# A change to a kernel

A Trainium2 kernel in raw Bass. Each change is traced through the code before it is run; then its result is given, and at the end why.

## The inputs

From the reference program:

~~~python
D_MODEL = 1024
BATCH = 1
SEQ = 2048
DEPTH = 1
HEAD_DIM = 64
MIX_WIDTH = D_MODEL
ATTN_WIDTH = MIX_WIDTH // 2
ATTN_Q_HEADS = ATTN_WIDTH // HEAD_DIM
ATTN_KV_HEADS = 2
KV_WIDTH = ATTN_KV_HEADS * HEAD_DIM
WINDOW = 128
ATTN_BLOCK = 128
RWKV_WIDTH = MIX_WIDTH // 4
RWKV_HEADS = RWKV_WIDTH // HEAD_DIM
DECAY_LORA = 64
ICLR_LORA = 64
RWKV_LN_EPS = 64e-5
GLA_VAL_WIDTH = MIX_WIDTH // 4
GLA_HEADS = 4
GLA_VAL_DIM = GLA_VAL_WIDTH // GLA_HEADS
GLA_KEY_WIDTH = GLA_VAL_WIDTH // 2
GLA_KEY_DIM = GLA_KEY_WIDTH // GLA_HEADS
GLA_GATE_LORA = 16
GLA_GATE_NORMALIZER = 16.0
GLA_CHUNK = 64
IN_SPLITS = (ATTN_WIDTH, KV_WIDTH, KV_WIDTH, ATTN_WIDTH,
             3 * RWKV_WIDTH, RWKV_WIDTH,
             GLA_KEY_WIDTH, GLA_KEY_WIDTH, GLA_VAL_WIDTH, GLA_VAL_WIDTH)
IN_WIDTH = 2 * ATTN_WIDTH + 2 * KV_WIDTH + 4 * RWKV_WIDTH + 2 * GLA_KEY_WIDTH + 2 * GLA_VAL_WIDTH
NORM_EPS = 1e-6
CHUNK = 64
Q_BLOCK = 128
EPS = 1e-6
N_HEADS_A = 8
N_KV_A = 2
N_IDX_HEADS = 8
def setup_inputs(seed=0):
    out = dict(first_inputs(seed))
    for name, value in second_inputs(seed + 1).items():
        if name != "x":
            out[name + "_2"] = value
    return out
def setup_inputs(seed=0):
    import zlib
    import numpy as np
    out = dict(_drawn_inputs(seed))
    spreads = {}
    factors = {'norm_post': 3.296,
     'attn_sinks': 8.0,
     'rwkv_mu_w': 8.0,
     'rwkv_mu_a': 2.94,
     'rwkv_w1': 3.865,
     'rwkv_w2': 3.975,
     'rwkv_a0': 6.757,
     'rwkv_k_k': 8.0,
     'rwkv_k_a': 4.717,
     'rwkv_ln_w': 5.855,
     'rwkv_ln_b': 8.0,
     'gla_gk_b': 5.833,
     'gla_norm_w': 5.874,
     'norm_g_2': 6.221,
     'merge_bias_2': 8.0,
     'q_norm_g_2': 8.0,
     'k_norm_g_2': 8.0}
    for name, (base, spread) in spreads.items():
        noise = np.random.default_rng([zlib.crc32(name.encode()), seed]).standard_normal(out[name].shape)
        drawn = base * np.exp(spread * noise) if base else spread * noise
        out[name] = __import__('jax').numpy.asarray(drawn.astype(out[name].dtype))
    for name, factor in factors.items():
        out[name] = (out[name] * factor).astype(out[name].dtype)
    return out
~~~

## The kernel

This version passes the check below. Parts that the changes do not touch are left out, as marked.

~~~python
import concourse.bass as bass
from concourse import mybir
from contextlib import ExitStack
import itertools
import numpy as np
F32 = mybir.dt.float32
I32 = mybir.dt.int32
U32 = mybir.dt.uint32
ALU = mybir.AluOpType
ACT = mybir.ActivationFunctionType
AX = mybir.AxisListType
P = 128
# ... lines 13 to 15 left out
TILES = SEQ // P
HEAD = 64
# ... lines 18 to 61 left out
def spread(ap, shape):
    return ap.broadcast_to(shape)
# ... lines 64 to 75 left out
    for which, quarter in ((0, 0.25), (1, 0.0)):
# ... lines 77 to 89 left out
def first_projections(nc, A, arena, w_rest, tables, stage1, keep, const, ahead):
    scale_ch, shift_ch = keep["scale_ch"], keep["shift_ch"]
    ident = const["ident"]
    with ExitStack() as ctx:
        sb = lambda n, s: ctx.enter_context(nc.sbuf_tensor("p1_" + n, s, F32))
        S = Signals(nc, "p1")
        B = [ctx.enter_context(nc.psum_tensor(f"p1_bank{i}", [P, 512], F32)) for i in range(8)]
# ... lines 97 to 107 left out
        flat = lambda ap: ap.rearrange("p a b -> p (a b)")
# ... lines 109 to 127 left out
        place = lambda c: moved[c] if c in moved else c + GK1 if c >= C_GQ else c
# ... lines 129 to 233 left out
                ch.link(nc.gpsimd.tensor_scalar(less, ahead["rows"][:, 1, :], -1.0, 1.0, ALU.mult, ALU.add))
# ... lines 235 to 545 left out
L_K, L_V, L_TOKV, L_SG, L_END = 0, 128, 256, 512, 768
# ... lines 547 to 549 left out
def mixers(nc, A, stage1, x1, arena, arena_loaded, x_early, keep, const, ahead, x, x1_stored):
    ident = const["ident"]
    with ExitStack() as ctx:
        sb = lambda n, s: ctx.enter_context(nc.sbuf_tensor("b1_" + n, s, F32))
        S = Signals(nc, "b1")
        banks8 = ctx.enter_context(nc.psum_tensor("b1_banks", [P, 8, 512], F32))
        RING, (ZB, XYB, STATE, OUT) = [banks8[:, i, :] for i in range(4)], [banks8[:, i, :] for i in range(4, 8)]
        rows, ahead_rows = sb("rows", [P, 3, R_W]), ahead["rows"]
# ... lines 558 to 567 left out
        late = sb("late", [P, 3, L_END])
# ... lines 569 to 572 left out
        pT = sb("pT", [P, 4, 4, P])
        am, nm, den = sb("am", [P, A_HEADS]), sb("nm", [P, A_HEADS]), sb("den", [P, A_HEADS])
# ... lines 575 to 592 left out
        flat = lambda ap: ap.rearrange("p a b -> p (a b)")
        rows_of = lambda t: slice(t * P, (t + 1) * P)
# ... lines 595 to 619 left out
        with nc.Block() as block:
# ... lines 621 to 678 left out
            def _(pool):
# ... lines 680 to 688 left out
                def key(n):
                    T = Staged(n)
# ... lines 691 to 696 left out
                def bonus_terms(n):
                    T = Staged(n)
# ... lines 699 to 702 left out
                def level_distances(n):
                    T = Staged(n)
# ... lines 705 to 729 left out
                def rwkv_terms(n):
                    T = Staged(n)
# ... lines 732 to 797 left out
            def _(pe):
# ... lines 799 to 925 left out
                def scores(n, pair_at):
                    T = Staged(n)
# ... lines 928 to 952 left out
                def gla_round(n, turn):
                    T = Staged(n)
# ... lines 955 to 958 left out
                    for l in range(4 * turn, 4 * turn + 4):
                        for h in range(G_HEADS):
                            r = slice(32 * h, 32 * h + 32)
                            keys, queries = (T.gkT[r, :], T.gqT[r, :]) if l == 0 else (gkl[r, l - 1, :], gql[r, l - 1, :])
# ... lines 963 to 968 left out
                def gla_out(n):
                    T = Staged(n)
# ... lines 971 to 979 left out
                def dense(n, piece):
                    half = piece // 4
                    if piece == 0:
                        pe.wait_ge(S["att_gated"], n + 1)
                        if n == 0:
                            pe.wait_ge(S["wout_loaded"], 16 * (KD // 2 + 1))
                    if piece % 4 == 0:
                        from_one(pe, S["r_taken"], 2 * n + half)
                    if piece == 2:
                        pe.wait_ge(S["yt1_taken"], n + 1)
                    for k in range(2 * (piece % 4), 2 * (piece % 4) + 2):
                        part = ys[:, n % 3, k * P:(k + 1) * P] if k < 4 else yT[:, k - 4, :]
                        last = mm(OUT[:, :], part, wout[:, k, half * 512:(half + 1) * 512], start=(k == 0), stop=(k == KD - 1))
                    if piece % 4 == 3:
                        last.then_inc(S["out_done"], 1)
# ... lines 995 to 1069 left out
            def _(act):
# ... lines 1071 to 1093 left out
                def level_exps(n):
                    T = Staged(n)
# ... lines 1096 to 1113 left out
                def exponentials(n, g):
                    act.wait_ge(S["max_ready"], n + 1)
                    first = 0 if n else P
# ... lines 1117 to 1120 left out
                def probabilities(n, j):
                    if j == 0:
                        act.wait_ge(S["den_ready"], n + 1)
                    first = 0 if n else P
# ... lines 1125 to 1128 left out
                def turned_probs(n, j):
                    act.wait_ge(S[f"prob{j}_done"], n + 1)
                    from_one(act, S["attT_done"], n)
                    first = 0 if n else 1
# ... lines 1133 to 1145 left out
                def gla_blocks(n):
                    act.wait_ge(S["gla1_part"], n + 1)
                    src = banks8[:, 0:4, :]
# ... lines 1149 to 1214 left out
            def _(dve):
# ... lines 1216 to 1219 left out
                def key_squares(n):
                    T = Staged(n)
# ... lines 1222 to 1250 left out
                def scaled_levels(n):
                    T = Staged(n)
# ... lines 1253 to 1257 left out
                def take_grams(n):
# ... lines 1259 to 1263 left out
                    for j in range(2):
                        dst = Gs[:, n % 2].rearrange("p k (q j) w t -> p k q j (w t)", j=2)[:, :, :, j]
# ... lines 1266 to 1302 left out
                def biased(n, pair_at):
# ... lines 1304 to 1310 left out
                    first = 0 if n else P
# ... lines 1312 to 1341 left out
                def turned_probs(n, j):
                    dve.wait_ge(S[f"prob{j}_done"], n + 1)
                    from_one(dve, S["attT_done"], n)
                    first = 0 if n else 1
                    part = lambda ap: ap[:, :, first:, :]
                    v.tensor_copy(part(pT[:, j, :, :].rearrange("p (e x) t -> p e x t", x=2)), part(bank_of(f"prob{j}", n).rearrange("p (e x t) -> p e x t", x=2, t=P))).then_inc(S[f"prob{j}_taken"], 1)
                def denominators(n):
                    dve.wait_ge(S["sink_exp"], n + 1)
                    ch.link(tt(den[:, :], den[:, :], am[:, :], ALU.add))
                    v.reciprocal(den[:, :], den[:, :]).then_inc(S["den_ready"], 1)
# ... lines 1352 to 1382 left out
                def out_sum(n):
                    dve.wait_ge(S["r_taken"], 2 * n + 2)
                    dve.wait_ge(S["out_rstd"], n + 1)
                    dve.wait_ge(S["x_loaded"], 16 * (n + 1))
                    stt(x[:, :], r[:, :], osum[:, 2:3], x[:, :], ALU.mult, ALU.add).then_inc(S["x1_ready"], 1)
# ... lines 1388 to 1456 left out
A2_HEADS, A2_KV = 8, 2
# ... lines 1458 to 1465 left out
T_QT, T_QI, T_W, T_ZA, T_BT, T_G, T_KT = 0, 512, 768, 768, 1280, 1792, 3840
# ... lines 1467 to 1476 left out
PAIRS = TILES // 2
# ... lines 1478 to 1493 left out
    return sum(len(s.units) for s in SLOTS[:j])
# ... lines 1495 to 1507 left out
def plan():
    dense = [("D", n, s / 2) for n in range(TILES) for s in range(12)] + [("D", TILES, s / 2) for s in range(0, 6, 2)]
# ... lines 1510 to 1512 left out
    order, at, pe, act, dve, done = [], 0, 0.0, 0.0, 0.0, (-1, 0)
    for step in dense:
        order.append(step)
        kind, n, s = step
        if kind == "D":
            pe, done = pe + 3.6, (n, s)
# ... lines 1519 to 1553 left out
def projections(nc, A, x1, arena, head_loaded, x_early, rest, stage, hTd, chosen, combined, KT, VC, tables, early, const, spare_rows, first_at, pr, x1_stored, gates_stored):
    ident = const["ident"]
    with ExitStack() as ctx:
        sb = lambda n, s: ctx.enter_context(nc.sbuf_tensor("p2_" + n, s, F32))
        S = Signals(nc, "p2")
        B = [ctx.enter_context(nc.psum_tensor(f"p2_bank{i}", [P, 512], F32)) for i in range(8)]
        FRONT, RING = B[0:4], B[4:8]
# ... lines 1561 to 1585 left out
        flat = lambda ap: ap.rearrange("p a b -> p (a b)")
        rows_of = lambda t: slice(t * P, (t + 1) * P)
# ... lines 1588 to 1599 left out
        with nc.Block() as block:
            @block.sync
            def _(sp):
# ... lines 1603 to 1625 left out
                def fetch_piece(e):
# ... lines 1627 to 1630 left out
                    load = lambda dst, src: sp.dma_start(dst, src).then_inc(S["piece_loaded"], 16)
# ... lines 1632 to 1763 left out
            def _(pe):
# ... lines 1765 to 1793 left out
                def turn_qk(n):
                    pe.wait_ge(S["qk_ready"], n + 1)
                    bank = bank_for("q_turn", n)
                    turned = flat(qk[:, :, :])
# ... lines 1798 to 1814 left out
                def loaded(name, n):
# ... lines 1816 to 1849 left out
                for kind, n, s in PLAN:
# ... lines 1851 to 1869 left out
                    if kind == "X":
# ... lines 1871 to 1875 left out
                        for q, head, kb in slot.units[s]:
                            at, width = blocks(slot.a)[kb]
                            rows = slice(32 * q, 32 * q + 32)
# ... lines 1879 to 1881 left out
            def _(act):
# ... lines 1883 to 1908 left out
                load = lambda dst, src: act.dma_start(dst, src).then_inc(S["early_loaded"], 16)
# ... lines 1910 to 1916 left out
                for kind, n, s in PLAN:
                    if kind == "D" and s == 0:
                        if n > 0:
                            act.wait_ge(S["zb_done"], n)
                            from_one(act, S["mix_taken"], n - 1)
                            f(flat(zb[:, :, :]), bank_of("zb", n - 1)[:, :], ACT.Silu).then_inc(S["zb_taken"], 1)
# ... lines 1923 to 1966 left out
            def _(dve):
# ... lines 1968 to 2025 left out
                def pool_u(n):
# ... lines 2027 to 2044 left out
                    tt(w1[:, :, 0:P], w2[:, :, HIST:], u[:, :, HIST:], ALU.subtract).then_inc(S["pooled_ready"], 1)
# ... lines 2046 to 2054 left out
                def index_sums(slot, m):
                    before = 4 * units_before(slot.j)
                    for q, head, kb in slot.units[m]:
# ... lines 2058 to 2064 left out
                        else:
                            dve.wait_ge(S["summed"], before + earlier[-1] + 1)
# ... lines 2067 to 2111 left out
                for kind, n, s in PLAN:
# ... lines 2113 to 2135 left out
                    if kind == "H" and SLOTS[n].b is not None:
                        if s == 0:
                            dve.wait_ge(S["act_halved"], n)
                        if s < SELECT_STEPS - 2:
                            for k in halvings(s, HALVINGS - ACT_HALVINGS, SELECT_STEPS - 2):
                                halve(SLOTS[n], ACT_HALVINGS + k)
                        elif s == SELECT_STEPS - 2:
                            candidates(SLOTS[n])
                        else:
                            select(SLOTS[n])
# ... lines 2146 to 2152 stand in the diff
def blocks_before(step):
    return sum(len(blocks(ORDER[k // PAIRS_A])) for k in range(step))
HALVES = (1, 2, 6, 7, 4, 5, 3)
# ... lines 2156 to 2192 stand in the diff
    with ExitStack() as ctx:
        sb = lambda n, s: ctx.enter_context(nc.sbuf_tensor("at_" + n, s, F32))
        S = Signals(nc, "at")
        B = [ctx.enter_context(nc.psum_tensor(f"at_bank{i}", [P, 512], F32)) for i in range(8)]
        FRONT, TURNED, OUT, SPARE = B[0:4], B[4:6], B[6], (B[7], B[2], B[3])
        qT, bias = sb("qT", [P, 2, 4, P]), sb("bias", [P, 2, SEQ])
        za, rest = sb("za", [P, 512]), sb("rest", [P, 2, T_KT - T_BT])
        s, pT = sb("s", [P, 2, 2, SEQ]), sb("pT", [P, 2, TILES, P])
        mx, nm = sb("mx", [P, 2, 4]), sb("nm", [P, 2, 8])
        den, rnum, rden = sb("den", [P, 2, 8]), sb("rnum", [P, 8]), sb("rden", [P, 8, HEAD])
        zR, aT = sb("zR", [P, 4, P]), sb("aT", [P, 2, 4, P])
        y, yb, o = sb("y", [P, 2, 2, 512]), sb("yb", [P, 2, 2, 512]), sb("o", [P, 2, D])
        T, Sy = sb("T", [P, 4, 256]), sb("Sy", [P, 4, 512])
        flat = lambda ap: ap.rearrange("p a b -> p (a b)")
        rows_of = lambda t: slice(t * P, (t + 1) * P)
        qT_of = lambda n: qT[:, n % 2, :, :] if n else first_at[:, 0:512].rearrange("p (c t) -> p c t", t=P)
# ... lines 2209 to 2215 stand in the diff
                eng.wait_ge(sem, count)
        with nc.Block() as block:
            @block.sync
            def _(sp):
                load = lambda name, dst, src: sp.dma_start(dst, src).then_inc(S[name], 16)
                def fetch_tile(n):
                    t = ORDER[n]
                    load(f"qT_loaded{n % 2}", flat(qT[:, n % 2, :, :]), stage[rows_of(t), T_QT:T_QI])
                    load(f"bias_loaded{n % 2}", bias[:, n % 2, 0:(t + 1) * P], chosen[rows_of(t), 0:(t + 1) * P])
                def fetch_za(n):
                    for g in range(A2_KV):
                        for e in range(2):
                            dst = za[64 * g:64 * g + 64, :].rearrange("p (c e t) -> p e c t", e=2, t=P)[:, e]
                            src = stage[ORDER[n] * P + 64 * e:ORDER[n] * P + 64 * e + 64, T_ZA + 256 * g:T_ZA + 256 * g + 256]
# ... lines 2230 to 2236 stand in the diff
                        load("rest_loaded", rest[:, e, :], stage[rows_of(ORDER[2 * m + e]), T_BT:T_KT])
                def fetch_x(m):
                    from_one(sp, S["out_stored"], 32 * m)
                    for e in range(2):
# ... lines 2241 to 2249 stand in the diff
                for k in range(RING_W):
# ... lines 2251 to 2271 stand in the diff
                tt = nc.gpsimd.tensor_tensor
                def halves_of_b(m):
                    pool.wait_ge(S["rest_loaded"], 32 * (m + 1))
                    if m > 0:
                        pool.wait_ge(S["spare_done"], place["a3", m - 1] + 1)
                    half = lambda e, k: rest[:, e, 256 * k:256 * k + 256]
                    moving_sums(half)
                def halves_of_a(m):
                    pool.wait_ge(S["aT_ready"], 2 * m + 2)
                    pool.wait_ge(S["spare_done"], place["b3", m] + 1)
                    half = lambda e, k: flat(aT[:, e, 2 * k:2 * k + 2, :])
                    moving_sums(half)
                def moving_sums(half):
# ... lines 2285 to 2287 left out
                    tt(T[:, 3, :], T[:, 1, :], half(0, 1), ALU.subtract).then_inc(S["T_ready"], 1)
                def stationary_sums(m):
                    pool.wait_ge(S["y_added"], 4 * m + 4)
                    from_one(pool, S["spare_done"], place["p3", m - 1] + 1 if m > 0 else 0)
                    y11, y12, y21, y22 = (y[:, e, k, :] for e in range(2) for k in range(2))
                    ch.link(tt(Sy[:, 0, :], y21, y22, ALU.add))
                    ch.link(tt(Sy[:, 1, :], Sy[:, 0, :], y11, ALU.subtract))
                    tt(Sy[:, 2, :], y11, y21, ALU.subtract)
                    tt(Sy[:, 3, :], y12, Sy[:, 1, :], ALU.subtract).then_inc(S["Sy_ready"], 1)
                WHERE = {"1": (0, 0), "2": (0, 0), "4": (0, 1), "5": (1, 1), "3": (1, 0)}
                def gated_b(name, m):
                    e, half = WHERE[name[1]]
                    pool.wait_ge(S["spare_taken"], place[name, m] + 1)
                    tt(yb[:, e, half, :], yb[:, e, half, :], gate("b", e, half), ALU.mult).then_inc(S["yb_ready"], 1)
                def gated_a(name, m):
                    e, half = WHERE[name[1]]
                    pool.wait_ge(S["spare_taken"], place[name, m] + 1)
                    pool.wait_ge(S["yb_ready"], 4 * m + 4)
                    ch.link(tt(y[:, e, half, :], y[:, e, half, :], gate("a", e, half), ALU.mult))
                    tt(y[:, e, half, :], y[:, e, half, :], yb[:, e, half, :], ALU.add).then_inc(S["y_added"], 1)
                def out_sum(name, m):
                    e, half = {"p2": (0, 0), "p4": (1, 0), "p5": (1, 1), "p3": (0, 1)}[name]
                    part = yb[:, half, e, :]
                    c = slice(512 * half, 512 * half + 512)
                    pool.wait_ge(S["spare_taken"], place[name, m] + 1)
                    pool.wait_ge(S["x_loaded"], 32 * (m + 1))
                    tt(o[:, e, c], o[:, e, c], part, ALU.add).then_inc(S["o_added"], 1)
                def store(m, e, added):
# ... lines 2316 to 2343 stand in the diff
                def spare_for(name, of):
                    from_one(pe, S["spare_taken"], USES.free[name, of])
                    bank = USES.bank[name, of]
                    if bank:
                        pe.wait_ge(S["masked"], 2 * LATE_BLOCK)
                    return SPARE[bank]
                def scores(step):
                    n, c = step // PAIRS_A, step % PAIRS_A
                    if c == 0 and n > 0:
# ... lines 2353 to 2359 stand in the diff
                            last = mm(FRONT[front_of(j) + g][:, 0:w], qT_of(n)[rows, c, :], KT[rows, at:at + w], start=True, stop=True)
                        last.then_inc(S["scores"], 1)
                        yield
                def turn_probabilities(step):
                    n, c = step // PAIRS_A, step % PAIRS_A
                    nb = len(blocks(ORDER[n]))
                    for g in range(2):
                        pe.wait_ge(S["probs"], 2 * step + g + 1)
                        for kb, (at, w) in enumerate(blocks(ORDER[n])):
                            j = 2 * blocks_before(step) + g * nb + kb
# ... lines 2370 to 2372 left out
                            last.then_inc(S["turned"], 1)
                            if (g * nb + kb) % 2:
                                yield
                def values(step):
                    n, c = step // PAIRS_A, step % PAIRS_A
                    pe.wait_ge(S["pT_taken"], 2 * blocks_before(step + 1))
                    if c == 0:
                        from_one(pe, S["aT_ready"], n)
                    for kt in range(ORDER[n] + 1):
                        for g in range(2):
                            last = mm(OUT[64 * g:64 * g + 64, c * P:(c + 1) * P], VC[:, kt, 64 * g:64 * g + 64], pT[:, g, kt, :],
                                      start=(kt == 0), stop=(kt == ORDER[n]))
                    last.then_inc(S["pv_done"], 1)
                def turn_denominators(n):
                    bank = spare_for("d", n)
                    pe.wait_ge(S["rden_ready"], n + 1)
                    for c in range(PAIRS_A):
# ... lines 2390 to 2408 stand in the diff
                        pe.wait_ge(S["T_ready"], 2 * m + (1 if name[0] == "b" else 2))
                        src = T[:, {5: 0, 6: 1, 7: 2, 4: 3}[q], :]
                    src = src.rearrange("p (k t) -> p k t", t=P)
                    for b in range(4):
                        for k in range(2):
                            last = mm(bank[:, b * P:(b + 1) * P], w[:, k, b * P:(b + 1) * P], src[:, k, :], start=(k == 0), stop=(k == 1))
                        if b == 3:
                            last.then_inc(S["spare_done"], 1)
# ... lines 2417 to 2423 stand in the diff
                    else:
                        pe.wait_ge(S["Sy_ready"], m + 1)
                        src = Sy[:, {5: 0, 6: 1, 7: 2, 3: 3}[q], :]
                    src = src.rearrange("p (k t) -> p k t", t=P)
                    for k in range(4):
                        last = mm(bank[:, :], src[:, k, :], w[:, k, :], start=(k == 0), stop=(k == 3))
# ... lines 2430 to 2443 stand in the diff
                    if c == 0 and 1 <= n <= TILES:
                        turn_denominators(n - 1)
                        if step - 1 < STEPS:
                            values(step - 1)
                        for _piece in first:
                            pass
                    else:
                        for _piece in first:
                            pass
                        if 0 <= step - 1 < STEPS:
# ... lines 2454 to 2467 left out
            def _(act):
                f = nc.scalar.activation
                for step in range(STEPS):
# ... lines 2471 to 2474 left out
                    for g in range(2):
                        h = 2 * c + g
                        f(s[:, step % 2, g, 0:w], s[:, step % 2, g, 0:w], ACT.Exp, scale=-1.0, bias=nm[:, n % 2, h:h + 1], accum_out=den[:, n % 2, h:h + 1]).then_inc(S["probs"], 1)
                    from_one(act, S["pv_done"], step)
                    for g in range(2):
                        for kb, (at, wide) in enumerate(blocks(tile)):
                            j = 2 * blocks_before(step) + g * nb + kb
                            act.wait_ge(S["turned"], j + 1)
                            f(flat(pT[:, g, at // P:(at + wide) // P, :]), TURNED[j % 2][:, 0:wide], ACT.Copy).then_inc(S["pT_taken"], 1)
            @block.vector
            def _(dve):
                v = nc.vector
                tt = v.tensor_tensor
                def mask(step, part):
# ... lines 2489 to 2502 left out
                    if part == 1:
                        dve.wait_ge(S["masked"], 2 * blocks_before(step + 1))
# ... lines 2505 to 2509 left out
                def join_heads(n):
                    dve.wait_ge(S["spare_done"], place["d", n] + 1)
                    dve.wait_ge(S["za_loaded"], 64 * (n + 1))
                    tt(flat(zR[:, :, :]), SPARE[USES.bank["d", n]][:, :], za[:, :], ALU.mult).then_inc(S["spare_taken"], 1)
                    dve.wait_ge(S["spare_taken"], place["d", n] + 1)
                    dve.wait_ge(S["pv_done"], PAIRS_A * (n + 1))
                    if n >= 2:
                        dve.wait_ge(S["spare_done"], place["a3", n // 2 - 1] + 1 if n % 2 else max(place["a1", n // 2 - 1], place["a2", n // 2 - 1]) + 1)
                        dve.wait_ge(S["T_ready"], 2 * (n // 2 - 1) + 2)
                    tt(flat(aT[:, n % 2, :, :]), OUT[:, :], flat(zR[:, :, :]), ALU.mult).then_inc(S["aT_ready"], 1)
                    dve.wait_ge(S["aT_ready"], n + 1)
                def take(name, m):
                    kind, q = name[0], int(name[1])
                    to = y if kind == "a" else yb
                    c11, c21, c12, c22 = to[:, 0, 0, :], to[:, 0, 1, :], to[:, 1, 0, :], to[:, 1, 1, :]
                    p1 = c12 if place[kind + "2", m] < place[kind + "6", m] else c11
                    u3 = c22 if place[kind + "4", m] < place[kind + "5", m] else c21
                    bank = SPARE[USES.bank[name, m]][:, :]
                    dve.wait_ge(S["spare_done"], place[name, m] + 1)
                    dve.wait_ge(S["spare_taken"], place[name, m])
                    if q == 1:
                        if kind == "b":
                            from_one(dve, S["o_added"], 4 * m)
                        if kind == "p":
                            dve.wait_ge(S["y_added"], 4 * m + 4)
                        last = v.tensor_copy(p1, bank)
                    elif q == 2:
                        last = tt(c11, bank, p1, ALU.add)
                    elif q == 6:
                        last = tt(c12, bank, p1, ALU.add)
                    elif q == 7:
                        last = tt(u3, bank, c12, ALU.add)
                    elif q == 4:
                        last = tt(c21, u3, bank, ALU.subtract)
                    elif q == 5:
                        tt(c22, bank, u3, ALU.add)
                        last = tt(c12, bank, c12, ALU.add)
# ... lines 2547 to 2571 stand in the diff
        sb = lambda n, s: ctx.enter_context(nc.sbuf_tensor(n, s, F32))
        dram = lambda n, s: nc.dram_tensor(n, s, F32, kind="Internal").ap()
        const = dict(ident=sb("ident", [P, P]), g_ch=sb("g_ch", [P, KD]))
        keep = dict(scale_ch=sb("scale_ch", [P, KD]), shift_ch=sb("shift_ch", [P, KD]), gate_row=dram("gate_row", (P, D)))
        stage1 = dram("stage1", (SEQ, M_END))
        x1, stage = dram("x1", (SEQ, D)), dram("stage", (SEQ, T_KT))
        hTd, chosen, combined = dram("hTd", (SEQ, D)), dram("chosen", (SEQ, SEQ)), dram("combined", (P, COMBINED))
        identity_loaded = nc.alloc_semaphore("identity_loaded")
# ... lines 2580 to 2585 left out
        with nc.sbuf_tensor("tables", [P, TILES, 2, ROT + IDX_ROT], F32) as tables, ExitStack() as mixing:
            ahead = {name: mixing.enter_context(nc.sbuf_tensor("ahead_" + name, shape, F32)) for name, shape in (("rows", [P, 3, R_W]), ("sums", [P, P]), ("chunk_of", [P, 2]))}
            arena = mixing.enter_context(nc.sbuf_tensor("arena", [P, HEAD_COLUMNS + A_HEADS * 2 * P], F32))
            with nc.sbuf_tensor("w_in_rest", [P, KD - W_HEAD, IN1 + GK1], F32) as w_rest:
# ... lines 2590 to 2594 left out
            with ExitStack() as second:
# ... lines 2596 to 2598 left out
                with ExitStack() as projecting:
                    rest = projecting.enter_context(nc.sbuf_tensor("w_in_2_rest", [P, KD, C2_GATES - C2_ZA], F32))
# ... lines 2601 to 2607 left out
        half = 1 << level
# ... lines 2609 to 2649 left out
    A, fed = {}, {}
    for name, a in arrays.items():
        fed["in_" + name] = a
        A[name] = nc.dram_tensor("in_" + name, a.shape, mybir.dt.from_np(a.dtype), kind="ExternalInput").ap()
# ... lines 2654 to 2656 left out
~~~

## The check

Each version is built for the chip and then run in the instruction-level simulator with its race detector on. The run must end, and the outputs must be finite and agree with the reference within bounds. A version can fail by a data race, a semaphore race, a deadlock, NaN or inf, wrong values, a read of memory that it has not written, or a refusal by the build. The simulator fills memory that was never written with NaN and refuses most reads of bytes that still belong to an earlier tile. The race detector takes semaphore waits and drains, with what follows from them, as order. Queue order serves between TensorE's matmuls and transposes, except in the row-tile case below; on another engine it does not order a compute instruction's write after an earlier compute instruction's read, whatever the distance. It also counts as data races, when nothing orders them, two engines on one PSUM bank and 32-partition quadrant, reads included; two matmuls from different row tiles of one tiling mode into one bank and quadrant; and two Pool instructions in which different Q7 cores both read or both write the same 16 partitions, the cores being counted from each operand's start partition. A wait on an engine's compute instruction covers its earlier compute instructions. Most reads of SBUF or PSUM bytes last written under another tensor's name are refused, padding included.

## Change 1, to the kernel above

~~~diff
--- before.py
+++ after.py
@@ -2146,7 +2146,7 @@
                     if kind == "H" and n == 0 and s == 0:
                         whole_tiles()
         S.close()
-ORDER = (2, 4, 6, 8, 10, 12, 14, 15, 13, 11, 9, 7, 5, 3, 1, 0)
+ORDER = (2, 15, 1, 14, 3, 12, 4, 11, 5, 10, 6, 9, 7, 8, 13, 0)
 PAIRS_A = A2_HEADS // A2_KV
 STEPS = PAIRS_A * TILES
 BLOCKS_OF = 2 * PAIRS_A
@@ -2156,37 +2156,49 @@
 HALF_W, SLOT_W, RING_W = 1024, 2048, 5
 SLOTS_W = 14
 COMBINED = SLOTS_W * SLOT_W
-LATE_PAIR = PAIRS - 1
-DENSE_EARLY = (("b1", "b2", "b6"), ("b7", "b4", "b5"), ("b3", "a1", "a2"), ("a6", "a7", "a4"), ("a5", "a3", "p1"), ("p2", "p6"), ("p7", "p4"), ("p5", "p3"))
-DENSE_LATE = (("b1", "b6", "b7"), ("b2", "b5", "b4"), ("b3", "a1", "a6"), ("a7", "a2", "a5"), ("a4", "a3", "p1"), ("p2", "p6"), ("p7", "p5"), ("p4", "p3"))
-LATE_BANK = {"d": 0, "1": 0, "2": 0, "6": 1, "7": 2, "5": 1, "4": 2, "3": 1}
+LAST = PAIRS - 1
+FIRST_DENSE = ((), (), (), ("b1", "b2"), ("b6", "b7"), ("b4", "b5"), ("b3",), ())
+DENSE = (("a1", "a2"), ("a6", "a7", "a4"), ("a5", "a3", "p1"), ("p2", "p4"), ("p6", "p7"), ("p5", "p3"), ("b1", "b2", "b6", "b7"), ("b4", "b5", "b3"))
+LAST_DENSE = (("a1", "a2", "a6"), ("a7", "a4", "a5", "a3"), ("p1", "p2", "p4"), ("p6", "p7", "p5", "p3"), ("B00", "B01"), ("A00", "A01"), ("B10", "B11"), ("P00", "P01"))
+END_DENSE = ("A10", "A11", "P10", "P11")
+LATE_STEP = STEPS - PAIRS_A
 def dense_of(step):
     m = step // BLOCKS_OF
-    if m < 1:
-        return ()
-    return (DENSE_LATE if m >= LATE_PAIR else DENSE_EARLY)[step % BLOCKS_OF]
+    if m > LAST:
+        return tuple((name, LAST) for name in END_DENSE)
+    names = (FIRST_DENSE if m == 0 else LAST_DENSE if m == LAST else DENSE)[step % BLOCKS_OF]
+    return tuple((name, m - 1 if name[0] in "ap" else m) for name in names)
 def slot_of(name):
     half = HALVES.index(int(name[1])) + (7 if name[0] == "a" else 0)
     return (7 + HALVES.index(int(name[1])), 0) if name[0] == "p" else (half // 2, half % 2)
 class Uses:
     def __init__(self):
         self.place, self.bank, self.free = {}, {}, {}
-        self.last_of_slot, self.y_place = {}, {}
-        last = {}
-        for step in range(STEPS + BLOCKS_OF):
-            late = step >= BLOCKS_OF * LATE_PAIR
-            n, m = step // PAIRS_A, step // BLOCKS_OF - 1
-            names = ([("d", n - 1)] if step % PAIRS_A == 0 and 1 <= n <= TILES else []) + [(name, m) for name in dense_of(step)]
+        self.loads, self.loads_of, self.last_of_load, self.loaded = [], {}, [], []
+        self.y_place = {}
+        last, in_buffer, rotated = {}, [0] * RING_W, 0
+        for step in range(STEPS + 1):
+            n = step // PAIRS_A
+            names = ([("d", n - 1)] if step % PAIRS_A == 0 and n >= 1 else []) + list(dense_of(step))
             for name, of in names:
                 k = len(self.place)
                 self.place[name, of] = k
-                bank = LATE_BANK[name[-1]] if late else 0
+                bank = rotated % 3
+                rotated += step >= LATE_STEP
                 self.bank[name, of], self.free[name, of] = bank, last.get(bank, 0)
                 last[bank] = k + 1
-                if name != "d":
-                    self.last_of_slot[SLOTS_W * of + slot_of(name)[0]] = k + 1
-                if name in ("a2", "a4", "a5", "a3"):
-                    self.y_place[name, of] = 4 * of + sum((e, of) in self.y_place for e in ("a2", "a4", "a5", "a3")) + 1
+                keys = [] if name[0] in "dP" else [(name[0], 0), (name[0], 1)] if name[0] in "AB" else [(of, slot_of(name)[0])]
+                for key in keys:
+                    if key not in self.loads:
+                        buffer = len(self.loads) % RING_W
+                        in_buffer[buffer] += 32 if key[0] == "A" else 16
+                        self.loads.append(key)
+                        self.loaded.append(in_buffer[buffer])
+                        self.last_of_load.append(0)
+                    self.last_of_load[self.loads.index(key)] = k + 1
+                self.loads_of[name, of] = [self.loads.index(key) for key in keys]
+                if name in ("a2", "a4", "a5", "a3") or name[0] == "A":
+                    self.y_place[name, of] = len(self.y_place) + 1
 USES = Uses()
 def attention(nc, A, x1, stage, chosen, combined, out, KT, VC, ring, const, first_at, gates_stored):
     ident = const["ident"]
@@ -2209,7 +2221,8 @@
         bias_of = lambda n: bias[:, n % 2, :] if n else first_at[:, 512:]
         gate = lambda kind, e, half: rest[:, e, (512 if kind == "a" else 1536) + 512 * half:(1024 if kind == "a" else 2048) + 512 * half]
         place, y_place = USES.place, USES.y_place
-        LATE_BLOCK = blocks_before(BLOCKS_OF * LATE_PAIR)
+        LATE_BLOCK = blocks_before(LATE_STEP)
+        end_wo = lambda h, k: s[:, h, k // 3, P + 512 * (k % 3):P + 512 * (k % 3) + 512] if k < 6 else flat(pT[:, h, 4 * k - 23:4 * k - 19, :])
         front_of = lambda j: 2 * (j % 2) if j < LATE_BLOCK else 0
         def from_one(eng, sem, count):
             if count > 0:
@@ -2230,7 +2243,7 @@
                             load("za_loaded", dst, src.rearrange("p (c t) -> p c t", t=P))
                 def fetch_rest(m):
                     from_one(sp, S["y_added"], 4 * m)
-                    if ORDER[2 * m] == TILES - 2:
+                    if max(ORDER[2 * m:2 * m + 2]) >= TILES - 2:
                         for b in range(2):
                             sp.wait_ge(gates_stored[b], 32 * PAIRS * GATE_CHUNKS // 4)
                     for e in range(2):
@@ -2241,9 +2254,25 @@
                         load("x_loaded", o[:, e, :], x1[rows_of(ORDER[2 * m + e]), :])
                 def fetch_weights(k):
                     if k >= RING_W:
-                        sp.wait_ge(S["spare_done"], USES.last_of_slot[k - RING_W])
-                    at = k % SLOTS_W * SLOT_W
-                    load(f"w_loaded{k % RING_W}", ring[:, k % RING_W, :], combined[:, at:at + SLOT_W])
+                        sp.wait_ge(S["spare_done"], USES.last_of_load[k - RING_W])
+                    of, slot = USES.loads[k]
+                    dst, loaded = ring[:, k % RING_W, :], f"w_loaded{k % RING_W}"
+                    if of == "B":
+                        load(loaded, dst.rearrange("p (c n) -> p c n", c=2), A["w_branch_b_2"][0][256 * slot:256 * slot + 256, :].rearrange("(c p) n -> p c n", p=P))
+                    elif of == "A":
+                        for g in range(A2_KV):
+                            r = 256 * g + 2 * HEAD * slot
+                            load(loaded, dst[HEAD * g:HEAD * g + HEAD, :].rearrange("p (c n) -> p c n", c=2), A["w_branch_a_2"][0][r:r + 2 * HEAD, :].rearrange("(c p) n -> p c n", p=HEAD))
+                    else:
+                        load(loaded, dst, combined[:, SLOT_W * slot:SLOT_W * slot + SLOT_W])
+                def fetch_end_wo():
+                    sp.wait_ge(S["turned"], 2 * blocks_before(LATE_STEP))
+                    sp.wait_ge(S["pv_done"], LATE_STEP)
+                    for h in range(2):
+                        rows = lambda k, w: A["w_out_2"][0][k * P:(k + w) * P, 512 * h:512 * h + 512].rearrange("(k p) n -> p k n", p=P)
+                        for k in (0, 3):
+                            load("wo_loaded", s[:, h, k // 3, P:P + 3 * 512].rearrange("p (k n) -> p k n", k=3), rows(k, 3))
+                        load("wo_loaded", flat(pT[:, h, 1:9, :]).rearrange("p (k n) -> p k n", k=2), rows(6, 2))
                 fetch_tile(1)
                 fetch_za(0)
                 fetch_rest(0)
@@ -2251,21 +2280,30 @@
                     fetch_weights(k)
                 fetch_x(0)
                 fetched = RING_W
-                for step in range(STEPS + BLOCKS_OF):
+                for step in range(STEPS + 1):
                     n, c = step // PAIRS_A, step % PAIRS_A
+                    m, at = step // BLOCKS_OF, step % BLOCKS_OF
                     if c == 0 and 1 <= n and n + 1 < TILES:
                         sp.wait_ge(S["masked"], 2 * blocks_before(PAIRS_A * n))
                         fetch_tile(n + 1)
                     if c == 1 and 1 <= n < TILES:
                         sp.wait_ge(S["spare_taken"], place["d", n - 1] + 1)
                         fetch_za(n)
-                    if step % BLOCKS_OF == 2 and 2 <= step // BLOCKS_OF <= PAIRS:
-                        fetch_x(step // BLOCKS_OF - 1)
-                    if step % BLOCKS_OF == 5 and 1 <= step // BLOCKS_OF < PAIRS:
-                        fetch_rest(step // BLOCKS_OF)
-                    while fetched < SLOTS_W * PAIRS and step >= BLOCKS_OF and USES.last_of_slot[fetched - RING_W] <= max(place[name, step // BLOCKS_OF - 1] for name in dense_of(step)) + 1:
+                    if at == (3 if m < LAST else 2) and 1 <= m <= LAST:
+                        fetch_rest(m)
+                    if at == (6 if m < LAST else 5) and 1 <= m <= LAST:
+                        fetch_x(m)
+                    if step == LATE_STEP + 1:
+                        fetch_end_wo()
+                    done = max([0] + [place[use] + 1 for use in dense_of(step)])
+                    while fetched < len(USES.loads) and USES.last_of_load[fetched - RING_W] <= done:
                         fetch_weights(fetched)
                         fetched += 1
+                for e in range(2):
+                    for h in range(2):
+                        sp.wait_ge(S["spare_taken"], place[f"P{e}{h}", LAST] + 1)
+                        sp.dma_start(out[rows_of(ORDER[2 * LAST + e]), 512 * h:512 * h + 512], o[:, e, 512 * h:512 * h + 512]).then_inc(S["out_stored"], 16)
+                sp.wait_ge(S["out_stored"], 16 * (2 * LAST + 4))
             @block.gpsimd
             def _(pool):
                 ch = Chain(pool, S["pool_step"])
@@ -2316,28 +2354,24 @@
                     pool.wait_ge(S["o_added"], added)
                     pool.dma_start(out[rows_of(ORDER[2 * m + e]), :], o[:, e, :]).then_inc(S["out_stored"], 16)
                 halves_of_b(0)
-                for m in range(PAIRS):
-                    late = m + 1 >= LATE_PAIR
-                    dense = DENSE_LATE if late else DENSE_EARLY
-                    for step_names in dense:
-                        for name in step_names:
-                            if name in ("b2", "b4", "b5", "b3"):
-                                gated_b(name, m)
-                            if name == "b3":
-                                halves_of_a(m)
-                            if name in ("a2", "a4", "a5", "a3"):
-                                gated_a(name, m)
-                            if name == "a3":
-                                stationary_sums(m)
-                            if name == "p3" and m + 1 < PAIRS:
-                                halves_of_b(m + 1)
-                            if name in ("p2", "p4", "p5", "p3"):
-                                out_sum(name, m)
-                            if name == ("p4" if late else "p5"):
-                                store(m, 1, 4 * m + 3)
-                            if name == "p3":
-                                store(m, 0, 4 * m + 4)
-                pool.wait_ge(S["out_stored"], 16 * TILES)
+                for step in range(STEPS):
+                    for name, m in dense_of(step):
+                        if name in ("b2", "b4", "b5", "b3"):
+                            gated_b(name, m)
+                        if name == "a1":
+                            halves_of_a(m)
+                        if name in ("a2", "a4", "a5", "a3"):
+                            gated_a(name, m)
+                        if name == "a3":
+                            stationary_sums(m)
+                        if name in ("p2", "p4", "p5", "p3"):
+                            out_sum(name, m)
+                        if name == "p7" and m + 1 < LAST:
+                            halves_of_b(m + 1)
+                        if name == "p5":
+                            store(m, 1, 4 * m + 3)
+                        if name == "p3":
+                            store(m, 0, 4 * m + 4)
             @block.tensor
             def _(pe):
                 mm, tr = nc.tensor.matmul, nc.tensor.transpose
@@ -2353,7 +2387,7 @@
                         pe.wait_ge(S[f"qT_loaded{n % 2}"], 16 * ((n + 1) // 2))
                     for kb, (at, w) in enumerate(blocks(ORDER[n])):
                         j = blocks_before(step) + kb
-                        before = j - 2 if j <= LATE_BLOCK else j - 1
+                        before = j - 2 if j < LATE_BLOCK + (LATE_BLOCK % 2 == 0) else j - 1
                         for g in range(2):
                             from_one(pe, S["masked"], 2 * before + g + 1)
                             rows = slice(64 * g, 64 * g + 64)
@@ -2390,19 +2424,21 @@
                         last = tr(bank[:, c * P:(c + 1) * P], flat(rden[:, 2 * c:2 * c + 2, :]), ident[:, :])
                     last.then_inc(S["spare_done"], 1)
                 def weights_of(name, m):
-                    slot, half = slot_of(name)
-                    k = SLOTS_W * m + slot
-                    pe.wait_ge(S[f"w_loaded{k % RING_W}"], 16 * (k // RING_W + 1))
-                    return ring[:, k % RING_W, half * HALF_W:] if name[0] != "p" else ring[:, k % RING_W, :]
+                    for k in USES.loads_of[name, m]:
+                        pe.wait_ge(S[f"w_loaded{k % RING_W}"], USES.loaded[k])
+                    return [ring[:, k % RING_W, :] for k in USES.loads_of[name, m]]
+                def halves_of_weights(name, m):
+                    w, half = weights_of(name, m)[0], slot_of(name)[1]
+                    return w if name[0] == "p" else w[:, half * HALF_W:half * HALF_W + HALF_W]
                 def branch(name, m):
                     q = int(name[1])
-                    bank, w = spare_for(name, m), weights_of(name, m)[:, 0:HALF_W].rearrange("p (k n) -> p k n", k=2)
+                    bank, w = spare_for(name, m), halves_of_weights(name, m).rearrange("p (k n) -> p k n", k=2)
                     if q in (1, 2, 3):
                         if name[0] == "b":
                             pe.wait_ge(S["rest_loaded"], 32 * (m + 1))
                             half = lambda e, k: rest[:, e, 256 * k:256 * k + 256]
                         else:
-                            pe.wait_ge(S["aT_ready"], 2 * m + 2)
+                            pe.wait_ge(S["aT_ready"], 2 * m + (2 if q == 3 else 1))
                             half = lambda e, k: flat(aT[:, e, 2 * k:2 * k + 2, :])
                         src = half(*{1: (0, 0), 2: (0, 1), 3: (1, 1)}[q])
                     else:
@@ -2417,7 +2453,7 @@
                         yield
                 def project(name, m):
                     q = int(name[1])
-                    bank, w = spare_for(name, m), weights_of(name, m).rearrange("p (k n) -> p k n", k=4)
+                    bank, w = spare_for(name, m), halves_of_weights(name, m).rearrange("p (k n) -> p k n", k=4)
                     if q in (1, 2, 4):
                         pe.wait_ge(S["y_added"], y_place[{1: "a2", 2: "a4", 4: "a5"}[q], m])
                         src = {1: y[:, 0, 0, :], 2: y[:, 0, 1, :], 4: y[:, 1, 1, :]}[q]
@@ -2430,14 +2466,41 @@
                         if k == 3:
                             last.then_inc(S["spare_done"], 1)
                         yield
-                def dense(step, names):
-                    for name in names:
-                        yield from (project if name[0] == "p" else branch)(name, step // BLOCKS_OF - 1)
-                for step in range(-1, STEPS + BLOCKS_OF):
+                def plain_branch(name, m):
+                    e, h = int(name[1]), int(name[2])
+                    bank, w = spare_for(name, m), weights_of(name, m)
+                    if name[0] == "B":
+                        pe.wait_ge(S["rest_loaded"], 32 * (m + 1))
+                        src = rest[:, e, 0:512].rearrange("p (k t) -> p k t", t=P)
+                    else:
+                        pe.wait_ge(S["aT_ready"], 2 * m + e + 1)
+                        src = aT[:, e, :, :]
+                    for b in range(4):
+                        for k in range(4):
+                            at = 1024 * (k % 2) + 512 * h + b * P
+                            last = mm(bank[:, b * P:(b + 1) * P], w[k // 2][:, at:at + P], src[:, k, :], start=(k == 0), stop=(k == 3))
+                        if b == 3:
+                            last.then_inc(S["spare_done"], 1)
+                        yield
+                def plain_project(name, m):
+                    e, h = int(name[1]), int(name[2])
+                    bank = spare_for(name, m)
+                    pe.wait_ge(S["wo_loaded"], 48 * (h + 1))
+                    for k in range(8):
+                        pe.wait_ge(S["y_added"], USES.y_place[f"A{e}{k // 4}", m])
+                        last = mm(bank[:, :], y[:, e, k // 4, k % 4 * P:k % 4 * P + P], end_wo(h, k), start=(k == 0), stop=(k == 7))
+                        if k == 7:
+                            last.then_inc(S["spare_done"], 1)
+                        if k % 2:
+                            yield
+                def dense(names):
+                    for name, m in names:
+                        yield from {"p": project, "P": plain_project, "A": plain_branch, "B": plain_branch}.get(name[0], branch)(name, m)
+                for step in range(-1, STEPS + 1):
                     n, c = step // PAIRS_A, step % PAIRS_A
                     pieces = scores(step + 1) if step + 1 < STEPS else iter(())
-                    names = dense_of(step)
-                    first, others = dense(step, names[:1]), dense(step, names[1:])
+                    names = dense_of(step) if step >= 0 else ()
+                    first, others = dense(names[:1]), dense(names[1:])
                     left = 4 * len(names[1:])
                     next(pieces, None)
                     next(pieces, None)
@@ -2547,25 +2610,42 @@
                     else:
                         last = tt(c12, bank, c12, ALU.add)
                     last.then_inc(S["spare_taken"], 1)
-                for step in range(-1, STEPS + BLOCKS_OF):
+                def take_plain(name, m):
+                    kind, e, h = name[0], int(name[1]), int(name[2])
+                    bank = SPARE[USES.bank[name, m]][:, :]
+                    dve.wait_ge(S["spare_done"], place[name, m] + 1)
+                    if kind == "B":
+                        dve.wait_ge(S["o_added"], 4 * m)
+                        tt(yb[:, e, h, :], bank, gate("b", e, h), ALU.mult).then_inc(S["spare_taken"], 1)
+                    elif kind == "A":
+                        tt(y[:, e, h, :], bank, gate("a", e, h), ALU.mult).then_inc(S["spare_taken"], 1)
+                        dve.wait_ge(S["spare_taken"], place[name, m] + 1)
+                        tt(y[:, e, h, :], y[:, e, h, :], yb[:, e, h, :], ALU.add).then_inc(S["y_added"], 1)
+                    else:
+                        c = slice(512 * h, 512 * h + 512)
+                        dve.wait_ge(S["x_loaded"], 32 * (m + 1))
+                        tt(o[:, e, c], bank, o[:, e, c], ALU.add).then_inc(S["spare_taken"], 1)
+                def take_all(names):
+                    for name, m in names:
+                        (take_plain if name[0] in "ABP" else take)(name, m)
+                def denominators(n):
+                    dve.wait_ge(S["probs"], 2 * PAIRS_A * (n + 1))
+                    v.reciprocal(rnum[:, :], den[:, n % 2, :]).then_inc(S["rden_small"], 1)
+                    dve.wait_ge(S["rden_small"], n + 1)
+                    v.tensor_copy(rden[:, :, :], spread(rnum[:, :].unsqueeze(2), [P, 8, HEAD])).then_inc(S["rden_ready"], 1)
+                for step in range(-1, STEPS + 1):
                     n, c = step // PAIRS_A, step % PAIRS_A
-                    names, m = dense_of(step), step // BLOCKS_OF - 1
-                    turning = c == 0 and 1 <= n <= TILES
-                    if turning:
-                        dve.wait_ge(S["probs"], 2 * step)
-                        v.reciprocal(rnum[:, :], den[:, (n - 1) % 2, :]).then_inc(S["rden_small"], 1)
-                        dve.wait_ge(S["rden_small"], n)
-                        v.tensor_copy(rden[:, :, :], spread(rnum[:, :].unsqueeze(2), [P, 8, HEAD])).then_inc(S["rden_ready"], 1)
+                    names = dense_of(step) if step >= 0 else ()
                     if step + 1 < STEPS:
                         mask(step + 1, 0)
-                    if turning:
+                    if c == 0 and n >= 1:
                         join_heads(n - 1)
-                    for name in names[:1]:
-                        take(name, m)
+                    take_all(names[:1])
                     if step + 1 < STEPS:
                         mask(step + 1, 1)
-                    for name in names[1:]:
-                        take(name, m)
+                    if c == PAIRS_A - 1 and step >= 0:
+                        denominators(n)
+                    take_all(names[1:])
         S.close()
 def build(nc, A, out):
     with ExitStack() as ctx:
~~~

### Trace

1. The hunks, in order.
- `ORDER` is permuted. Position 0 stays tile 2, and the last two positions are 13 and 0.
- The dense tables become `FIRST_DENSE`, `DENSE`, `LAST_DENSE` and `END_DENSE`. `dense_of` now mixes block indices, and `LATE_STEP` is 60.
- `Uses` gets a load list, load counts per ring buffer, bank rotation from step 60 and a running `y_place`.
- `end_wo` places the last output weights in `s` and `pT`. `fetch_rest`'s gate condition changes.
- `fetch_weights` gains "A"/"B" loads, and `fetch_end_wo` is new.
- The SP loop runs to step 64 with moved fetches. SP makes the last four stores.
- The Pool loop goes by step, with `halves_of_a` at a1 and `halves_of_b` at p7.
- PE: `before`, weight waits, `aT_ready` counts, `plain_branch` and `plain_project`.
- DVE: `take_plain`, `take_all`, and `denominators` moved to c == 3. The body of `take` is unchanged.

2. ORDER. Tile 2 still matches `first_at`. `fetch_tile(1)` now loads tile 15 at the start. Are its `stage` and `chosen` rows complete? In the old code tile 15 was position 7. It was fetched at SP step 24, and its `za` at step 29 just before `fetch_rest(3)`, whose gate wait was the first. Those stores were therefore already ordered before this phase. Only the gates need `gates_stored`, and `max(ORDER[2 * m:2 * m + 2]) >= TILES - 2` holds for m = 0 (2, 15) and m = 1 (1, 14). Closed.

3. Load list. Each of m = 0..6 uses 14 slots, making 98 loads. B0, B1, A0, A1 are 98 to 101, in buffers 3, 4, 0, 1. A loads issue two DMAs, and `in_buffer` adds 32. Each reload waits `last_of_load[k - RING_W]`. Does step 60 get load 99 in time? It needs load 94 (p6, step 59), and SP at step 59 has `done` past p3, so 98 to 101 are issued there. Step 59 needs 94 to 97: 94 and 95 follow step 57, 96 and 97 follow step 58. Closed.

4. End weights. `end_wo` uses `s` columns 128 to 1663 and `pT` tiles 1 to 8. Steps 60 to 63 serve tile 0, which is 128 wide, so they touch columns 0 to 127 and `pT` tile 0. Before loading, SP waits `turned` for all blocks before step 60 and `pv_done` 60. That covers the PE reads and, through `probs` and `pT_taken`, the ACT writes. Six DMAs give 96, and `48 * (h + 1)` matches at the final count. At h = 0 the wait of 48 can be met by a mix of all six DMAs: the Trainium skill warns that DMAs sharing one semaphore can fill each other's counts. Only 48 of 96 is needed for P00, while the second three are issued without a wait between. This is a suspected race: `for h in range(2)` has no intervening wait, and `plain_project` waits `S["wo_loaded"], 48 * (h + 1)`. DMAs from one queue are not completion-ordered by that skill page. Whether the detector treats same-queue increments so is not settled by printed lines: `rest_loaded` waits the sum of its two DMAs, whereas `fetch_za` always waits its full set. It stands as possible.

5. Late banks. `LATE_BLOCK` is a multiple of 4, thus even. Block j = LATE_BLOCK uses FRONT 0 and 1, last used by j-2. `j < LATE_BLOCK + 1` gives j-2 there and j-1 afterwards. Spare uses in banks 2 and 3 wait `masked` 2 * LATE_BLOCK. Closed.

6. Denominators. At step 4n+3 DVE waits `probs` 8(n+1). ACT reaches that from mask(4n+3), done one DVE step earlier. `rden` is rewritten only after `join_heads(n-1)` waited `spare_done` of d(n-1), which PE raises after reading it, and that PE work followed `rden_ready`, covering the read of `rnum`. Closed.

7. Deadlock with four names on one bank. The third dense use waits for a take that DVE makes after `mask(step + 1, 1)`. The interleaving loop lies in left-out lines. Jumps from a small tile to a large one, apart from 8 to 13 at step 55, fall on at = 3, whose names are only ("p2","p4") or ("b1","b2"), and p2 or b1 is taken before mask part 1. For step 55 and for four names on a 4-block tile (step 14) the printed lines do not decide.

8. Pool. `fetch_rest(m)` waits `y_added` 4m, after all gate reads. `halves_of_b(m+1)` waits `rest_loaded` and a3 of m. `halves_of_a(m)` waits `aT_ready` 2m+2, raised at step 8(m+1), and b3. T is free in both cases. The removed Pool wait on `out_stored` is replaced by SP's 16 * 18 = 288, from 14 Pool stores and 4 SP stores. Closed.

9. Order of the products against `take`. The old tables gave p1, p2, p6, p7, p4, p5, p3 and, late, p1, p2, p6, p7, p5, p4, p3. The new `DENSE` gives `("a5", "a3", "p1"), ("p2", "p4"), ("p6", "p7"), ("p5", "p3")`. So p4 comes before p6 and p7. Does `take` still hold? For p, `to = yb`. place[p2] < place[p6] gives p1 = c12, and place[p4] < place[p5] gives u3 = c22.
- p1: c12 = M1.
- p2: c11 = M2 + c12.
- p4: `last = tt(c21, u3, bank, ALU.subtract)`, so c21 = c22 - M4.
- p6: c12 = M6 + c12.
- p7: `last = tt(u3, bank, c12, ALU.add)`, which first gives c22 the value U3.

At p4, c22 is `yb[:, 1, 1, :]`, which still holds the gated b half from `gated_b("b5", m)`. Nothing later adds U3 to c21: p5 writes c22 and c12, and p3 writes c12.

10. Could Pool repair it? `out_sum("p4")` uses (e, half) = (1, 0), so `part = yb[:, 0, 1, :]`, which is c21. It waits for p4's take, not for p7's, and adds it into `o[:, 1, 0:512]`. `store(m, 1, 4m+3)` then writes it out. No repair exists.

For m = 0, this spoils tile 15, columns 0 to 511. `LAST_DENSE` has p1, p2, p4, p6 likewise, so m = 0..6 are all affected. The a and b orders keep 7 before 4 and are sound.

11. Is the stale read a memory fault instead? `yb[:, 1, 1, :]` was written by DVE and Pool under the same name. p1's take waits `y_added` 4m+4, which follows Pool's writes and reads of `yb`. The read is initialized, ordered and finite. q7's later write of c22 waits `spare_taken`, which covers p4's read.

12. Plain tail. B writes `yb` after `o_added` 28. A writes `y` after p3's `spare_done`. P adds to `o` after `x_loaded` 256, and SP stores after `spare_taken`. No further certain fault appears.

13. Weighing. The certain fault is p4 taken before U3 exists: it puts a gated b value in place of U3 in the first 512 columns of seven tiles. It is finite and holds on every schedule. The `wo_loaded` half count (step 4) and the unseen interleave (step 7) are only possible faults. The forecast is wrong values.

Verdict before the run: it gives wrong values (chance of passing: 4 in 100).

### Result

The version failed with a semaphore race.

~~~text
SemaphoreRace: PE (I-30380) waits for semaphore $125 at_wo_loaded >= 48, which can be met by SP (I-24912) (incremented it to 16), SP (I-24913) (incremented it to 32), SP (I-24914) (incremented it to 48) and also by SP (I-24915) (incremented it to 64), SP (I-24916) (incremented it to 80), SP (I-24917) (incremented it to 96): on hardware the wait may pass after either.
~~~

## Trying a fix

Step 4 suspected this: PE waits `at_wo_loaded` >= 48, but SP issues all six increments unwaited, so I-24915 to I-24917 can replace I-24912 to I-24914. Each half needs its own semaphore. With `take` unchanged, step 9's premature p4 must also move behind p6 and p7, or wrong values follow.

~~~diff
--- before.py
+++ after.py
@@ -2159,6 +2159,6 @@
 LAST = PAIRS - 1
 FIRST_DENSE = ((), (), (), ("b1", "b2"), ("b6", "b7"), ("b4", "b5"), ("b3",), ())
-DENSE = (("a1", "a2"), ("a6", "a7", "a4"), ("a5", "a3", "p1"), ("p2", "p4"), ("p6", "p7"), ("p5", "p3"), ("b1", "b2", "b6", "b7"), ("b4", "b5", "b3"))
-LAST_DENSE = (("a1", "a2", "a6"), ("a7", "a4", "a5", "a3"), ("p1", "p2", "p4"), ("p6", "p7", "p5", "p3"), ("B00", "B01"), ("A00", "A01"), ("B10", "B11"), ("P00", "P01"))
+DENSE = (("a1", "a2"), ("a6", "a7", "a4"), ("a5", "a3", "p1"), ("p2", "p6"), ("p7", "p4"), ("p5", "p3"), ("b1", "b2", "b6", "b7"), ("b4", "b5", "b3"))
+LAST_DENSE = (("a1", "a2", "a6"), ("a7", "a4", "a5", "a3"), ("p1", "p2", "p6"), ("p7", "p4", "p5", "p3"), ("B00", "B01"), ("A00", "A01"), ("B10", "B11"), ("P00", "P01"))
 END_DENSE = ("A10", "A11", "P10", "P11")
 LATE_STEP = STEPS - PAIRS_A
@@ -2272,6 +2272,6 @@
                         rows = lambda k, w: A["w_out_2"][0][k * P:(k + w) * P, 512 * h:512 * h + 512].rearrange("(k p) n -> p k n", p=P)
                         for k in (0, 3):
-                            load("wo_loaded", s[:, h, k // 3, P:P + 3 * 512].rearrange("p (k n) -> p k n", k=3), rows(k, 3))
-                        load("wo_loaded", flat(pT[:, h, 1:9, :]).rearrange("p (k n) -> p k n", k=2), rows(6, 2))
+                            load(f"wo_loaded{h}", s[:, h, k // 3, P:P + 3 * 512].rearrange("p (k n) -> p k n", k=3), rows(k, 3))
+                        load(f"wo_loaded{h}", flat(pT[:, h, 1:9, :]).rearrange("p (k n) -> p k n", k=2), rows(6, 2))
                 fetch_tile(1)
                 fetch_za(0)
@@ -2486,5 +2486,5 @@
                     e, h = int(name[1]), int(name[2])
                     bank = spare_for(name, m)
-                    pe.wait_ge(S["wo_loaded"], 48 * (h + 1))
+                    pe.wait_ge(S[f"wo_loaded{h}"], 48)
                     for k in range(8):
                         pe.wait_ge(S["y_added"], USES.y_place[f"A{e}{k // 4}", m])
~~~

Each `wo_loaded{h}` receives exactly three increments of 16, so 48 is its full count. One more semaphore name is needed, which `Signals` likely makes on demand. With p7 before p4, c22 holds its sum when c21 is formed. Every step keeps its number of uses and loads, and Pool still adds p2, p4, p5, p3. The main risk is a further fault that the race hid, perhaps in the left-out interleaving. Chance of passing: 80 in 100.

The patched version stopped with an error in the simulator.

~~~text
RuntimeError: Attempt to update semaphore #116 at_out_stored but it's being used by a software dma
~~~

### A second try, on top of the first

The first try's fault is gone: no `at_wo_loaded` race is reported, and another fault that it hid now shows. The run stopped before outputs were compared, so the product order is still unproven. The message says that semaphore #116, `at_out_stored`, is in use by a software DMA when another update is tried. `store` raises it from `pool.dma_start`, the software path, fourteen times. The change's new loop on SP also raises `S["out_stored"]` from `sp.dma_start`, the hardware path, four times, and waits for 16 * 18 = 288. A repair must keep the two kinds apart and still wait for every store. A new `end_stored` counts SP's four, 64; `out_stored` keeps Pool's 14, 16 * 14 = 224. Moving the stores to Pool would undo part of the change. No other printed semaphore of this phase mixes them.

~~~diff
--- before.py
+++ after.py
@@ -2303,6 +2303,7 @@
                     for h in range(2):
                         sp.wait_ge(S["spare_taken"], place[f"P{e}{h}", LAST] + 1)
-                        sp.dma_start(out[rows_of(ORDER[2 * LAST + e]), 512 * h:512 * h + 512], o[:, e, 512 * h:512 * h + 512]).then_inc(S["out_stored"], 16)
-                sp.wait_ge(S["out_stored"], 16 * (2 * LAST + 4))
+                        sp.dma_start(out[rows_of(ORDER[2 * LAST + e]), 512 * h:512 * h + 512], o[:, e, 512 * h:512 * h + 512]).then_inc(S["end_stored"], 16)
+                sp.wait_ge(S["out_stored"], 16 * 2 * LAST)
+                sp.wait_ge(S["end_stored"], 16 * 4)
             @block.gpsimd
             def _(pool):
~~~

`out_stored` is now raised only by Pool's DMAs and `end_stored` only by SP's, so neither mixes the paths. The waits of 224 and 64 are the full totals, and `fetch_x` still waits 32 * m on Pool's stores alone. A further semaphore name is added, as the first try did without refusal. What remains is wrong values or a race at the tail, not yet excluded by a finished run; the recounted orders speak against both. Chance of passing: 85 in 100.

The patched version passed the check.

The run confirms the patched version as a whole, which was not run on a chip; no run tested the p4 move alone. It cures both semaphore faults. "Each half needs its own semaphore" is too strong: a wait for 96 would also serve. Moving p4 gives up its place before p6 and p7. That `Signals` makes names on demand was guessed.

## Why change 1 failed

Among DMA increments of one semaphore, one that a wait does not count is harmless only when it is ordered after the wait or after the increments counted. The `h` = 1 loads were neither, since DMAs of one issuing engine finish independently (the Trainium skill's DMA page). Before the change these loads did not exist.

The second rule is the simulator's: a semaphore in use by a software DMA takes no update from SP's DMA. Only Pool stored before.

A chip would be at risk from the first fault too: P00 could multiply by weights that have not landed. No chip run shows it (not run).

The trace in hindsight. Step 4 found the exact pair of lines and cited the right warning, then left it as "possible" because "Whether the detector treats same-queue increments so is not settled by printed lines". The rule was available. The check lists semaphore races among the failures, and the cited warning does not rest on which queue issues the DMAs.

Step 13 carried the mistake into the ranking. It set the half count aside as only possible, while the checker objects to the wait itself. Wrong values come out only when outputs are compared, after the run, so the race comes first.

Step 8 closed the stores too early. It checked the total, 288 "from 14 Pool stores and 4 SP stores", but not that one semaphore was raised by both DMA paths. The run after the first try stopped there, and step 12 passed over it as well.

Step 3 is off by one load: load 98 needs only load 93 (p4, step 58), so SP issues it at step 58 and only 99 to 101 at step 59; its conclusion stands.

Steps 9 and 10 hold by the code, though no run shows them alone. The patched version takes p7 before p4, so U3 is in c22 when p4 reads it.

To carry over. When a change puts several DMAs in flight on one semaphore, check for every wait that each increment it does not count is ordered after the wait or after the increments it counts, and otherwise wait for the full sum or use separate semaphores; issue from one queue does not give that order. Check also that Pool's DMAs and SP's do not raise the same semaphore.
